# A change to a kernel

A Trainium2 kernel in raw Bass. Each change is traced through the code before it is run; then its result is given, and at the end why.

## The inputs

From the reference program:

~~~python
D_MODEL = 1024
BATCH = 1
SEQ = 512
DEPTH = 2
DEC_BATCH = 1
DEC_SEQ = 512
PAST_LEN = 128
N_MIXERS = 2
N_POOL_LAYERS = (DEPTH + 1) // 2
N_ATTN_LAYERS = DEPTH // 2
POOL_WINDOWS = (2, 4, 8, 16)
N_POOL_GROUPS = len(POOL_WINDOWS)
POOL_GROUP_DIM = D_MODEL // N_POOL_GROUPS
HEAD_DIM = 128
N_HEADS = D_MODEL // HEAD_DIM
N_KV_HEADS = 2
GQA_GROUP = N_HEADS // N_KV_HEADS
QKV_DIM = (N_HEADS + 2 * N_KV_HEADS) * HEAD_DIM
ROPE_AXIS_DIM = HEAD_DIM // 2
ROPE_THETA = 10000.0
GRID_W = 64
Q_BLOCK = 128
D_FF = int(math.ceil(8 * D_MODEL / 3 / 256) * 256)
EPS = 1e-6
kernel_name = "hybrid_pool_gqa_axialrope_encoder"
_drawn_inputs = setup_inputs
def setup_inputs(seed: int = 0) -> dict:
    key = jax.random.key(seed)
    ks = jax.random.split(key, 16)
    f32 = jnp.float32
    nrm = lambda k, shape, s: jax.random.normal(k, shape, f32) * s
    return {
        "x_prompt": nrm(ks[0], (BATCH, SEQ, D_MODEL), 1.0),
        "x_sample": nrm(ks[1], (DEC_BATCH, DEC_SEQ, D_MODEL), 1.0),
        "norm_mix": 1.0 + nrm(ks[2], (DEPTH, D_MODEL), 0.05),
        "norm_ffn": 1.0 + nrm(ks[3], (DEPTH, D_MODEL), 0.05),
        "pool_w": nrm(ks[4], (N_POOL_LAYERS, N_POOL_GROUPS, POOL_GROUP_DIM, POOL_GROUP_DIM), POOL_GROUP_DIM ** -0.5),
        "pool_b": nrm(ks[5], (N_POOL_LAYERS, N_POOL_GROUPS, POOL_GROUP_DIM), 0.02),
        "pool_scale": 1.0 + nrm(ks[6], (N_POOL_LAYERS, D_MODEL), 0.1),
        "attn_w_qkv": nrm(ks[7], (N_ATTN_LAYERS, D_MODEL, QKV_DIM), D_MODEL ** -0.5),
        "attn_q_gain": 1.0 + nrm(ks[8], (N_ATTN_LAYERS, HEAD_DIM), 0.05),
        "attn_k_gain": 1.0 + nrm(ks[9], (N_ATTN_LAYERS, HEAD_DIM), 0.05),
        "attn_w_o": nrm(ks[10], (N_ATTN_LAYERS, N_HEADS * HEAD_DIM, D_MODEL), (N_HEADS * HEAD_DIM) ** -0.5),
        "ffn_w_gate_up": nrm(ks[11], (DEPTH, D_MODEL, 2 * D_FF), D_MODEL ** -0.5),
        "ffn_w_down": nrm(ks[12], (DEPTH, D_FF, D_MODEL), D_FF ** -0.5),
    }
def setup_inputs(seed=0):
    import zlib
    import numpy as np
    out = dict(_drawn_inputs(seed))
    spreads = {}
    factors = {'attn_q_gain': 8.0, 'attn_k_gain': 8.0}
    for name, (base, spread) in spreads.items():
        noise = np.random.default_rng([zlib.crc32(name.encode()), seed]).standard_normal(out[name].shape)
        drawn = base * np.exp(spread * noise) if base else spread * noise
        out[name] = __import__('jax').numpy.asarray(drawn.astype(out[name].dtype))
    for name, factor in factors.items():
        out[name] = (out[name] * factor).astype(out[name].dtype)
    return out
~~~

## The kernel

This version passes the check below. Parts that the changes do not touch are left out, as marked.

~~~python
from contextlib import ExitStack
import concourse.bass as bass
from concourse import mybir
F32 = mybir.dt.float32
F32R = mybir.dt.float32r
ALU = mybir.AluOpType
ACT = mybir.ActivationFunctionType
AX = mybir.AxisListType
P = 128
D = 1024
KC = D // P
T = 512
NB = 2
DFF = 2816
NF = DFF // P
# ... lines 16 to 20 left out
REACH = max(WINDOWS) // 2
# ... lines 22 to 35 left out
G_A11, G_S1, G_S2, G_S4, G_S3, G_A12, G_A22 = range(7)
N_SPLIT = 18 + 5 * (NF - 3)
# ... lines 38 to 40 left out
def build(nc, x_prompt, x_sample, norm_mix, norm_ffn, pool_w, pool_b, pool_scale, w_qkv, q_gain,
          k_gain, w_o, w_gu, w_down, rope_cos, rope_sin, band_tab, y_prompt, y_sample):
    with ExitStack() as ctx:
        base = (nc.sbuf_base + 31) // 32 * 32
        K = 1024
# ... lines 46 to 74 left out
        for layer in range(2):
            H[layer] |= {"T4": o_act, "T3": o_act + 16 * K, "T1": o_ring + 32 * K}
            H[layer] = {k: at(f"h{layer}_{k}", [P, 4, 2, T], F32R, off) for k, off in H[layer].items()}
        f_t4 = at("f_t4", [P, 4, 2, T], F32, o_act)
        f_t3 = at("f_t3", [P, 4, 2, T], F32, o_act + 16 * K)
        f_t2 = [at(f"f_t2_{layer}", [P, 4, 2, T], F32, o_h + (32 * K, 0)[layer]) for layer in range(2)]
# ... lines 81 to 110 left out
        bank = [ctx.enter_context(nc.psum_tensor(f"bank{i}", [P, T], F32)) for i in range(8)]
# ... lines 112 to 115 left out
        def sem(name):
            return ctx.enter_context(nc.semaphore(name))
# ... lines 118 to 126 left out
        w_hi, w_lo = sem("w_hi"), sem("w_lo")
        n_sq, n_acc, n_add, n_ms, n_sqrt = sem("n_sq"), sem("n_acc"), sem("n_add"), sem("n_ms"), sem("n_sqrt")
        n_rstd, n_wide, n_stat = sem("n_rstd"), sem("n_wide"), sem("n_stat")
        n_full, n_hi, n_lo = sem("n_full"), sem("n_hi"), sem("n_lo")
# ... lines 131 to 137 stand in the diff
        t_1, t_2, t_3, t_4 = sem("t_1"), sem("t_2"), sem("t_3"), sem("t_4")
        stored = {k: sem(f"stored_{k}") for k in D_ACT}
        wd_in = {k: [sem(f"wd_in_{k}_{i}") for i in range(NBLK // 2)] for k in wd}
# ... lines 141 to 180 left out
        def add_count(k, r):
            return ADD0[k] + sum(1 for cb in SEQ[k][:r + 1] if cb in DIRECT[k])
        def sq_tile(k, r):
# ... lines 184 to 194 stand in the diff
            return 2 * NF * layer + 2 * i + gate
        def up_raw(layer, i):
            return raw[:, unit(layer, i, 0) % RAW, :]
        def gate_raw(layer, i):
            return raw[:, unit(layer, i, 1) % RAW, :]
        def unit_landed(eng, layer, i, gate):
            n = unit(layer, i, gate)
            eng.wait_ge(fr_in[n % RAW], 16 * (n // RAW + 1))
# ... lines 203 to 225 left out
        def load_gu(q, layer, i, gate):
            n = unit(layer, i, gate)
            if layer == 0 and n < 2:
                q.wait_ge(pw_lo_done, n + 1)
            elif layer == 1 and i < 2 and (i, gate) != (1, 1):
                q.wait_ge(w_lo, N_ATT)
            elif n >= RAW:
                prev = n - RAW - 2 * NF * layer
                c = prev // 2
                q.wait_ge(f_sum, 4 * (NF * layer + c + 1))
                if prev % 2:
                    q.wait_ge(f_lo, split_no(layer, c, G_A22))
                else:
                    q.wait_ge(f_lo, max(split_no(layer, c, G_S3), split_no(layer, c, G_A12)))
# ... lines 240 to 439 left out
        def _(pe):
            def product(out, parts, first, last, done=None):
                n = len(parts)
                for i, (w, m) in enumerate(parts):
                    ins = pe.matmul(out, w, m, start=first and i == 0, stop=last and i == n - 1)
# ... lines 445 to 450 left out
            def columns(src, out, first):
                for i in range(NT):
                    ins = pe.matmul(out[:, i:i + 1], src[:, i * P:(i + 1) * P], ones[:, 0:1],
                                    start=first and i == 0, stop=True, skip_group_check=True)
                return ins
            def spread(cols, first, out):
                for i in range(NT):
                    ins = pe.transpose(out[:, i * P:(i + 1) * P],
                                       cols[:, first + i:first + i + 1].to_broadcast([P, P]), ident[:, :])
                return ins
            def sum_square(k, r, out):
# ... lines 462 to 465 left out
                ins = columns(sq_tile(k, r), out, k == 1 and c == 0)
# ... lines 467 to 470 left out
            def wide(k, b, out):
                pe.wait_ge(n_rstd, 2 * (k - 1) + b + 1)
                spread(n_inv, NT * b, out).then_inc(n_wide, 1)
            pe.wait_ge(ident_made, 2)
            def turn_x(b, chunks):
# ... lines 476 to 478 left out
                for c in chunks:
# ... lines 480 to 488 left out
                    for i in range(NT):
                        ins = pe.transpose(b_down[c % 4][:, i * P:(i + 1) * P], xin[b][:, i, c * P:(c + 1) * P],
                                           ident[:, :])
                    ins.then_inc(x_turned, 1)
            def pool(b, c):
# ... lines 494 to 498 left out
                for i in range(NT):
                    if c == 0:
                        pe.wait_ge(t_norm, NT * b + i + 1)
                    first, last = max(i * P - REACH, 0), min((i + 1) * P + REACH, T)
                    kind = 0 if i == 0 else 2 if i == NT - 1 else 1
                    ins = pe.matmul(bank[q % 3][:, first:last], xrms[b][i // 2][:, i % 2, c * P:(c + 1) * P],
                                    band[:, c // 2, kind, 0:last - first], start=i == 0, stop=i == NT - 1,
                                    skip_group_check=True)
                ins.then_inc(m_band, 1)
# ... lines 508 to 544 left out
            wide(1, 0, bank[3])
# ... lines 546 to 554 left out
            mix(1, 2)
            sum_square(1, 10, bank[3])
            sum_square(1, 11, bank[3])
# ... lines 558 to 570 stand in the diff
                elif k == 5 and i >= 2:
                    pe.wait_ge(c12, n - 1)
                elif k == 5 and i == 1:
                    pe.wait_ge(n_stat, 4 * layer + 2)
                elif k == 6:
                    pe.wait_ge(s_p1, n + 1)
                elif k == 3:
                    pe.wait_ge(s_p5, n + 1)
                elif k == 7:
                    pe.wait_ge(s_u2, n + 1)
# ... lines 581 to 594 stand in the diff
                pe.wait_ge(w2_lo, N_BLOCK * layer + k + 1)
                pe.wait_ge(a2_lo, N_BLOCK * layer + k + 1)
                n = blk_len(k)
                for f in range(n):
                    first = jj == 0 and f == 0
                    for m in range(4):
                        if first and q == 0 and m == 2:
                            pe.wait_ge(c11, NF * (layer + 1))
                        elif first and q == 0 and m == 3:
                            pe.wait_ge(c12, NF * (layer + 1))
                        elif first and q == 1 and m == 3:
                            pe.wait_ge(s_g0, NF * (layer + 1))
                        elif first and q >= 2:
# ... lines 608 to 610 left out
                        for t, (w, h) in enumerate(three(whi, wlo, a2[:, s, f, 0, :], a2[:, s, f, 1, :])):
                            ins = pe.matmul(banks[m][:, :], w, h, start=q in (0, 1, 3) and first and t == 0,
                                            stop=q in (1, 5, 6) and jj == NBLK - 1 and t == 2, skip_group_check=True)
                        if jj == NBLK - 1:
                            ins.then_inc(rows_done, 1)
                if jj < NBLK - 1:
                    ins.then_inc(block_done, 1)
            def turn_y(u):
# ... lines 619 to 624 left out
                for c in range(4):
# ... lines 626 to 629 left out
                    else:
                        src = x[:, 4 + u - 12, T + c * P:T + (c + 1) * P]
                    ins = pe.transpose(bank[u % 4][:, c * P:(c + 1) * P], src, ident[:, :])
# ... lines 633 to 646 stand in the diff
                gate_up(layer, 0, 5)
                gate_up(layer, 2, 2)
                gate_up(layer, 1, 5)
# ... lines 650 to 665 stand in the diff
                        gate_up(layer, i, 2)
                    gate_up(layer, i, 4)
                for b in range(N_BLOCK):
                    if layer == 0 and b == N_BLOCK - NBLK + 2:
                        mean_square(2, 0, bank[1]).then_inc(n_ms, 1)
                    elif layer == 0 and b == N_BLOCK - NBLK + 3:
                        wide(2, 0, bank[1])
# ... lines 673 to 699 left out
            def head_square(p, out, bank_free):
# ... lines 701 to 707 left out
                for i in range(NT):
                    ins = pe.matmul(out[:, i:i + 1], qsq[p % 2][:, i * P:(i + 1) * P], ones[:, 0:1],
                                    start=True, stop=True)
                ins.then_inc(p_ms, 1)
# ... lines 712 to 716 left out
            def values(b, banks, quarter):
# ... lines 718 to 721 left out
                for t in range(2 * (quarter % 2), 2 * (quarter % 2) + 2):
# ... lines 723 to 730 left out
                    for i, (w, m) in enumerate(parts):
                        ins = pe.matmul(out, w, m, start=half == 0 and t % 2 == 0 and i == 0,
# ... lines 733 to 766 left out
            def turn_probs(a, tiles):
                pe.wait_ge(a_prob, 4 * a + 4)
                for sc in tiles:
# ... lines 770 to 774 left out
                    for i in range(4):
                        ins = pe.transpose(b_turn[r % 3][:, i * P:(i + 1) * P], prob[:, i, sc * P:(sc + 1) * P],
# ... lines 777 to 867 left out
        def _(act):
# ... lines 869 to 891 left out
            def root(k, b, src):
                if k > 1 and b == 0:
                    act.wait_ge(n_ms, 2 * k - 3)
                else:
                    act.wait_ge(n_add, add_count(k, KC * (b + 1) - 1))
                nc.scalar.activation(n_inv[:, NT * b:NT * (b + 1)], src[:, 0:NT], ACT.Sqrt, bias=epst[:, 0:1],
                                     scale=1.0 / D).then_inc(n_sqrt, 1)
# ... lines 899 to 906 left out
            def b0_hi(layer, c):
                act.wait_ge(h_full, 16 * layer + c + 1)
                dst = H[layer]["B11" if c < 4 else "B21"]
                nc.scalar.copy(dst[:, c % 4, 0, :], f_t4[:, c % 4, c // 4, :]).then_inc(h_hi, 1)
            def t1_hi(layer, j):
                act.wait_ge(h_t, 8 * layer + j + 1)
                nc.scalar.copy(H[layer]["T1"][:, j, 0, :], f_t2[layer][:, j, 1, :]).then_inc(h_hi, 1)
            def t2_hi(layer, j):
                act.wait_ge(h_t, 8 * layer + 4 + j + 1)
                nc.scalar.copy(H[layer]["T2"][:, j, 0, :], f_t2[layer][:, j, 1, :]).then_inc(h_hi, 1)
            def b22_hi(layer, j):
# ... lines 918 to 929 stand in the diff
                if i >= 1:
                    for q in range(p, p + n):
                        act.wait_ge(d_p[PLACE_USED[q]], NF * layer + i)
                elif layer == 1:
                    act.wait_ge(wo_filled, 13 + (p + n - 1) // 2)
                elif p == G_S2:
                    act.wait_ge(m_filled, 16)
                s = 4 * (NF * layer + i)
                if p in (G_A11, G_A12):
                    unit_landed(act, layer, i, 0)
                    src = up_raw(layer, i)[:, T * (p == G_A12):T * (p == G_A12) + T]
                elif p == G_A22:
                    unit_landed(act, layer, i, 1)
                    src = gate_raw(layer, i)[:, T:2 * T]
                elif p == G_S1:
                    act.wait_ge(f_sum, s + 2)
                    src = gate_raw(layer, i)[:, 0:T]
                elif p == G_S3:
                    act.wait_ge(f_sum, s + 1)
                    src = up_raw(layer, i)[:, 0:n * T]
                else:
                    act.wait_ge(f_sum, s + (3 if p + n - 1 == G_S2 else 4))
                    src = s_tmp[:, p - G_S2:p - G_S2 + n, :]
                dst = ring[:, p, 0, :]
                if n == 2:
                    dst = ring[:, p:p + 2, 0, :]
                    if p == G_S3:
                        src = src.rearrange("p (s t) -> p s t", s=2)
                elif p in (G_S2, G_S4):
                    src = s_tmp[:, p - G_S2, :]
                nc.scalar.copy(dst, src).then_inc(f_hi, 1)
            def snap_p1(layer, i):
                n, j = NF * layer + i, NPAIR * layer + i // 2
                act.wait_ge(d_p[1], n + 1)
# ... lines 964 to 969 left out
            def snap_p5(layer, i):
                n, j = NF * layer + i, NPAIR * layer + i // 2
                act.wait_ge(d_p[5], n + 1)
                if j > 0 and i % 2 == 0:
                    act.wait_ge(stored["T1"], 16 * j)
                    act.wait_ge(t_2, j)
                elif j > 0:
                    act.wait_ge(stored["T2"], 16 * j)
                    act.wait_ge(t_4, j)
                nc.scalar.copy(act_tiles(layer, i)[2][:, :], bank_of(i)[2][:, :]).then_inc(s_p5, 1)
            def snap_u2(layer, i):
                n, j = NF * layer + i, NPAIR * layer + i // 2
                act.wait_ge(d_p[6], n + 1)
# ... lines 983 to 992 left out
            def silu_0(layer, i):
                n = NF * layer + i
                act.wait_ge(d_p[4], n + 1)
                act.wait_ge(act1, n + 1)
                nc.scalar.activation(act_tiles(layer, i)[2][:, :], bank_of(i)[0][:, :], ACT.Silu).then_inc(s_g0, 1)
# ... lines 998 to 1046 left out
            def gained_hi(u):
                act.wait_ge(pw_in[u], 16)
                for j in range(4):
                    part = slice(256 * j, 256 * (j + 1))
                    ins = nc.scalar.activation(pw_hi[:, u, part], raw[:, u, part], ACT.Copy,
                                               scale=vec[:, V_MIX + 4 * u + j:V_MIX + 4 * u + j + 1])
                ins.then_inc(pw_hi_done, 1)
# ... lines 1054 to 1068 left out
            w_split(0, 0, G_A11)
# ... lines 1070 to 1079 left out
            root(1, 0, bank[3])
# ... lines 1081 to 1096 left out
            w_split(0, 0, G_S3, 2)
# ... lines 1098 to 1100 left out
            square(1, 13, x_mixed)
            b0_hi(0, 6)
            b0_hi(0, 7)
            square(1, 14, x_mixed)
# ... lines 1105 to 1153 stand in the diff
                        if i + 1 < NF:
                            load_gu(act, layer, i + 1, 1)
                        w_split(layer, i, G_A22)
                        snap_p1(layer, i)
                        if i + 1 < NF:
# ... lines 1159 to 1168 stand in the diff
                    if i + 1 < NF:
                        w_split(layer, i + 1, G_S3, 2)
                block_hi(layer, 0)
                block_hi(layer, 1)
                silu_0(layer, NF - 1)
# ... lines 1174 to 1190 left out
            root(2, 0, bank[1])
# ... lines 1192 to 1345 left out
            root(3, 0, bank[1])
            keep_wide(3, 0, bank[1])
            for c in range(KC):
# ... lines 1349 to 1352 left out
                if c == 4:
                    w_split(1, 0, G_A11)
                elif c == 5:
                    w_split(1, 0, G_S3, 2)
# ... lines 1357 to 1363 stand in the diff
                if u < 12:
                    i = u // 2 if u < 8 else NT + u - 8
                    nc.scalar.copy(yout[:, i, 0:T], bank[u % 4][:, :]).then_inc(y_act, 1)
# ... lines 1367 to 1381 left out
        def _(dve):
            def split_lo(i):
                dve.wait_ge(w_hi, i + 1)
                nc.vector.tensor_tensor(aw[:, slot(i), 1, :], raw[:, raw_of(i), :],
                                        aw[:, slot(i), 0, :].bitcast(F32), ALU.subtract).then_inc(w_lo, 1)
            def inverse(k, b):
                cols = n_inv[:, NT * b:NT * (b + 1)]
                dve.wait_ge(n_sqrt, 2 * (k - 1) + b + 1)
                nc.vector.reciprocal(cols, cols).then_inc(n_rstd, 1)
# ... lines 1391 to 1398 left out
            def norm_lo(b, c):
                i = KC * b + c
                dve.wait_ge(n_hi, i + 1)
                nc.vector.tensor_tensor(half_lo[b][:, c, :], full_of[b][i % 2][:, :], half_hi[b][:, c, :].bitcast(F32),
                                        ALU.subtract).then_inc(n_lo, 1)
            def b0_full(layer, c):
                dve.wait_ge(n_stat, 4 * layer + 1)
                g = GAIN[2 * layer + 1] + c
                nc.vector.scalar_tensor_tensor(f_t4[:, c % 4, c // 4, :], x[:, c, tok(0)], vec[:, g:g + 1],
                                               stat[0][:, :], ALU.mult, ALU.mult).then_inc(h_full, 1)
            def b0_lo(layer, c):
                dve.wait_ge(h_hi, 28 * layer + c + 1)
                dst = H[layer]["B11" if c < 4 else "B21"]
                nc.vector.tensor_tensor(dst[:, c % 4, 1, :], f_t4[:, c % 4, c // 4, :], dst[:, c % 4, 0, :].bitcast(F32),
                                        ALU.subtract).then_inc(h_lo, 1)
            def b1_full(layer, c):
# ... lines 1415 to 1421 left out
                nc.vector.scalar_tensor_tensor(f_t3[:, c % 4, 1 - c // 4, :], x[:, c, tok(1)], vec[:, g:g + 1],
                                               scale[:, :], ALU.mult, ALU.mult).then_inc(h_full, 1)
            def t1_full(layer, j):
                dve.wait_ge(h_full, 16 * layer + 8 + j + 1)
                nc.vector.tensor_tensor(f_t2[layer][:, j, 1, :], f_t3[:, j, 1, :], f_t4[:, j, 0, :],
                                        ALU.subtract).then_inc(h_t, 1)
            def t1_lo(layer, j):
                dve.wait_ge(h_hi, 28 * layer + 8 + j + 1)
                h = H[layer]["T1"]
                nc.vector.tensor_tensor(h[:, j, 1, :], f_t2[layer][:, j, 1, :], h[:, j, 0, :].bitcast(F32),
                                        ALU.subtract).then_inc(h_lo, 1)
            def t2_full(layer, j):
                dve.wait_ge(h_full, 16 * layer + 12 + j + 1)
                nc.vector.tensor_tensor(f_t2[layer][:, j, 1, :], f_t3[:, j, 0, :], f_t2[layer][:, j, 1, :],
# ... lines 1436 to 1448 stand in the diff
                                        ).then_inc(h_tp, 1)
            def b22_lo(layer, j):
                dve.wait_ge(h_hi, 28 * layer + 16 + j + 1)
                h = H[layer]["B22"]
                nc.vector.tensor_tensor(h[:, j, 1, :], f_t3[:, j, 0, :], h[:, j, 0, :].bitcast(F32),
                                        ALU.subtract).then_inc(h_lo, 1)
            def t3_lo(layer, j):
                dve.wait_ge(h_hi, 28 * layer + 20 + j + 1)
                dve.wait_ge(h_tp, 8 * layer + 4 + j + 1)
                h = H[layer]["T3"]
                nc.vector.tensor_tensor(h[:, j, 1, :], f_t3[:, j, 1, :], h[:, j, 0, :].bitcast(F32),
                                        ALU.subtract).then_inc(h_lo, 1)
            def t4_lo(layer, j):
                dve.wait_ge(h_hi, 28 * layer + 24 + j + 1)
                h = H[layer]["T4"]
                nc.vector.tensor_tensor(h[:, j, 1, :], f_t4[:, j, 1, :], h[:, j, 0, :].bitcast(F32),
                                        ALU.subtract).then_inc(h_lo, 1)
            def w_split(layer, i, p, n=1):
                dve.wait_ge(f_hi, split_no(layer, i, p))
                if p in (G_A11, G_A12):
                    src = up_raw(layer, i)[:, T * (p == G_A12):T * (p == G_A12) + T]
                elif p == G_A22:
                    src = gate_raw(layer, i)[:, T:2 * T]
                elif p == G_S1:
                    src = gate_raw(layer, i)[:, 0:T]
                elif p == G_S3:
                    src = up_raw(layer, i)[:, 0:n * T]
                    if n == 2:
                        src = src.rearrange("p (s t) -> p s t", s=2)
                else:
                    src = s_tmp[:, p - G_S2:p - G_S2 + n, :] if n == 2 else s_tmp[:, p - G_S2, :]
                if n == 2:
                    hi, lo = ring[:, p:p + 2, 0, :], ring[:, p:p + 2, 1, :]
                else:
                    hi, lo = ring[:, p, 0, :], ring[:, p, 1, :]
                nc.vector.tensor_tensor(lo, src, hi.bitcast(F32), ALU.subtract).then_inc(f_lo, 1)
            def add_c11(layer, i):
                n, t = NF * layer + i, act_tiles(layer, i)[0]
                dve.wait_ge(d_p[2], n + 1)
                dve.wait_ge(s_p1, n + 1)
                nc.vector.tensor_tensor(t[:, :], bank_of(i)[1][:, :], t[:, :], ALU.add).then_inc(c11, 1)
            def add_c12(layer, i):
                n, t = NF * layer + i, act_tiles(layer, i)[1]
                dve.wait_ge(d_p[3], n + 1)
                dve.wait_ge(s_u2, n + 1)
                nc.vector.tensor_tensor(t[:, :], bank_of(i)[2][:, :], t[:, :], ALU.add).then_inc(c12, 1)
            def add_c22(layer, i):
                n, t = NF * layer + i, act_tiles(layer, i)[2]
                dve.wait_ge(d_p[7], n + 1)
                dve.wait_ge(s_p5, n + 1)
                nc.vector.tensor_tensor(t[:, :], bank_of(i)[0][:, :], t[:, :], ALU.add).then_inc(c22, 1)
            def hidden_1(layer, i):
                n, t = NF * layer + i, act_tiles(layer, i)
                dve.wait_ge(s_g1, n + 1)
                dve.wait_ge(c12, n + 1)
                nc.vector.tensor_tensor(t[1][:, :], t[2][:, :], t[1][:, :], ALU.mult).then_inc(act1, 1)
            def hidden_0(layer, i):
                n, t = NF * layer + i, act_tiles(layer, i)
                dve.wait_ge(s_g0, n + 1)
                dve.wait_ge(c11, n + 1)
                nc.vector.tensor_tensor(t[0][:, :], t[2][:, :], t[0][:, :], ALU.mult).then_inc(act0, 1)
            def pair_sums(layer, i):
                n, t = NF * layer + i, act_tiles(layer, i)
                dve.wait_ge(act0, n + 1)
                dve.wait_ge(act1, n + 1)
                if i % 2 == 0:
# ... lines 1515 to 1535 stand in the diff
                dve.wait_ge(f_sum, s + 3)
                nc.vector.tensor_tensor(s_tmp[:, 1, :], up[:, T:2 * T], s_tmp[:, 0, :], ALU.subtract
                                        ).then_inc(f_sum, 1)
            def block_lo(layer, k):
# ... lines 1540 to 1542 left out
                nc.vector.tensor_tensor(w2[:, k % 3, 0:n, 1, :], src, w2[:, k % 3, 0:n, 0, :].bitcast(F32),
                                        ALU.subtract).then_inc(w2_lo, 1)
                dve.wait_ge(a2_hi, N_BLOCK * layer + k + 1)
                s = (k + 1) % 3
                nc.vector.tensor_tensor(a2[:, s, 0:n, 1, :], raw2[:, act_slot(layer, k), 0:n, :],
                                        a2[:, s, 0:n, 0, :].bitcast(F32), ALU.subtract).then_inc(a2_lo, 1)
            def down_sum(layer, n):
# ... lines 1550 to 1554 left out
                part = blk(jj)
                if n < 12 and n % 2 == 0:
                    dve.wait_ge(w2_lo, N_BLOCK * layer + jj + 1)
                    dve.wait_ge(wd_in["A21"][jj // 2], 32 * (layer + 1))
                    nc.vector.tensor_tensor(wd["A11"][:, part, :], wd["A11"][:, part, :], wd["A21"][:, part, :],
                                            ALU.subtract).then_inc(s2_sum, 1)
                elif n < 12:
# ... lines 1562 to 1566 left out
                    nc.vector.tensor_tensor(s2_of(jj), wd["A22"][:, part, :], wd["A11"][:, part, :], ALU.subtract
                                            ).then_inc(s2_sum, 1)
                elif n < 18:
                    nc.vector.tensor_tensor(wd["A21"][:, part, :], wd["A21"][:, part, :], wd["A22"][:, part, :],
                                            ALU.add).then_inc(s2_sum, 1)
                else:
                    dve.wait_ge(w2_lo, N_BLOCK * layer + NBLK + jj + 1)
                    dve.wait_ge(s2_sum, done + 2 * jj + 2)
                    nc.vector.tensor_tensor(wd["A12"][:, part, :], wd["A12"][:, part, :], s2_of(jj), ALU.subtract
# ... lines 1576 to 1587 left out
            def pooled_lo(b, c):
                q = KC * b + c
                dve.wait_ge(m_hi, q + 1)
                nc.vector.tensor_tensor(half_lo[b][:, c, :], bank[q % 3][:, :], half_hi[b][:, c, :].bitcast(F32),
                                        ALU.subtract).then_inc(m_lo, 1)
# ... lines 1593 to 1603 left out
            def gained_lo(u):
                dve.wait_ge(pw_hi_done, u + 1)
                for j in range(4):
                    part = slice(256 * j, 256 * (j + 1))
                    ins = nc.vector.scalar_tensor_tensor(
# ... lines 1609 to 1646 left out
            w_split(0, 0, G_A11)
# ... lines 1648 to 1653 left out
            inverse(1, 0)
# ... lines 1655 to 1671 left out
            w_split(0, 0, G_S3, 2)
# ... lines 1673 to 1680 left out
            add_mixed(1, 6)
            add_mixed(1, 7)
            b0_lo(0, 6)
# ... lines 1684 to 1756 stand in the diff
                        hidden_0(layer, i - 1)
                        w_split(layer, i, G_A22)
                        pair_sums(layer, i - 1)
                        if i + 1 < NF:
                            w_split(layer, i + 1, G_A11)
                            block_sums(layer, i + 1)
                    if i + 1 < NF:
                        w_split(layer, i + 1, G_S1)
                    add_c12(layer, i)
                    if i + 1 < NF:
                        w_split(layer, i + 1, G_S2, 2)
                    add_c22(layer, i)
                    hidden_1(layer, i)
                    if i > 2:
                        add_c11(layer, i)
                    if i + 1 < NF:
                        w_split(layer, i + 1, G_S3, 2)
                block_lo(layer, 0)
                block_lo(layer, 1)
                hidden_0(layer, NF - 1)
                pair_sums(layer, NF - 1)
# ... lines 1778 to 1786 left out
            inverse(2, 0)
# ... lines 1788 to 1914 left out
            for a in range(16):
# ... lines 1916 to 1930 left out
                else:
                    splits_after(a - 1)
                    for h in range(4):
                        dve.wait_ge(o1_hi, h + 1)
                        nc.vector.tensor_tensor(o_lo[1][:, h, :], q_of(h, 1), o_hi[1][:, h, :].bitcast(F32),
                                                ALU.subtract).then_inc(o1_split, 1)
# ... lines 1937 to 1951 left out
            for h in range(4, HEADS):
                dve.wait_ge(o1_hi, h + 1)
                nc.vector.tensor_tensor(o_lo[1][:, h, :], q_of(h, 1), o_hi[1][:, h, :].bitcast(F32),
                                        ALU.subtract).then_inc(o1_split, 1)
# ... lines 1956 to 1959 left out
            inverse(3, 0)
            b0_full(1, 0)
            for c in range(1, KC):
# ... lines 1963 to 1967 left out
                if c == 5:
                    w_split(1, 0, G_A11)
                elif c == 6:
# ... lines 1971 to 1979 stand in the diff
                if u < 8:
                    nc.vector.tensor_copy(yout[:, u // 2, T:D], bank[u % 4][:, :]).then_inc(y_dve, 1)
                elif u < 12:
# ... lines 1983 to 2001 left out
        def _(pool):
# ... lines 2003 to 2009 left out
            def add_squares(k, r):
# ... lines 2011 to 2017 left out
                nc.gpsimd.tensor_tensor(out=stat[b][:, :], in0=stat[b][:, :], in1=sqr[i % 2][:, :],
                                        op=ALU.add).then_inc(n_acc, 1)
            def block_sums_13(layer, i):
                up, gate = up_raw(layer, i), gate_raw(layer, i)
                unit_landed(pool, layer, i, 0)
                unit_landed(pool, layer, i, 1)
                pool.wait_ge(f_lo, split_no(layer, i, G_A11))
                nc.gpsimd.tensor_tensor(out=up[:, 0:T], in0=up[:, 0:T], in1=gate[:, 0:T], op=ALU.subtract
                                        ).then_inc(f_sum, 1)
                nc.gpsimd.tensor_tensor(out=gate[:, 0:T], in0=gate[:, 0:T], in1=gate[:, T:2 * T], op=ALU.add
                                        ).then_inc(f_sum, 1)
            def block_sums_24(layer, i):
                up, gate = up_raw(layer, i), gate_raw(layer, i)
                s = 4 * (NF * layer + i)
                if i >= 1:
                    pool.wait_ge(f_lo, split_no(layer, i - 1, G_S4))
# ... lines 2034 to 2093 left out
def tables():
# ... lines 2095 to 2105 left out
    for g, w in enumerate(WINDOWS):
        for kind, i in enumerate((0, 1, NT - 1)):
            first = max(i * P - REACH, 0)
# ... lines 2109 to 2133 left out
~~~

## The check

Each version is built for the chip and then run in the instruction-level simulator with its race detector on. The run must end, and the outputs must be finite and agree with the reference within bounds. A version can fail by a data race, a semaphore race, a deadlock, NaN or inf, wrong values, a read of memory that it has not written, or a refusal by the build. The simulator fills memory that was never written with NaN and refuses most reads of bytes that still belong to an earlier tile.

## Change 1, to the kernel above

~~~diff
--- before.py
+++ after.py
@@ -131,7 +131,8 @@
         m_band, m_hi, m_lo, m_filled, m_x = sem("m_band"), sem("m_hi"), sem("m_lo"), sem("m_filled"), sem("m_x")
         fr_in = [sem(f"fr_in{i}") for i in range(RAW)]
         f_sum, f_hi, f_lo = sem("f_sum"), sem("f_hi"), sem("f_lo")
-        h_full, h_t, h_tp, h_hi, h_lo = sem("h_full"), sem("h_t"), sem("h_tp"), sem("h_hi"), sem("h_lo")
+        h_full, h_d, h_t, h_tp = sem("h_full"), sem("h_d"), sem("h_t"), sem("h_tp")
+        h_hi, h_lo = sem("h_hi"), sem("h_lo")
         d_p = {k: sem(f"d_p{k}") for k in range(1, 8)}
         s_p1, s_p5, s_u2, s_g0, s_g1 = sem("s_p1"), sem("s_p5"), sem("s_u2"), sem("s_g0"), sem("s_g1")
         c11, c12, c22, act0, act1 = sem("c11"), sem("c12"), sem("c22"), sem("act0"), sem("act1")
@@ -184,11 +185,11 @@
             return sq_ring[k][(add_count(k, r) - ADD0[k] - 1) % len(sq_ring[k])]
         def last_of(k, b):
             return max(i for i, cb in enumerate(SEQ[k]) if cb[1] == b and cb not in DIRECT[k])
-        EARLY = {0: (1, 3, 5, 5, 2, 2, 4), 1: (6, 10, 11, 12, 13, 7, 14), 2: (8, 15, 16, 16, 17, 9, 18)}
+        EARLY = {0: (1, 3, 9, 9, 2, 2, 4), 1: (5, 10, 11, 12, 13, 6, 15), 2: (7, 14, 16, 16, 18, 8, 19)}
         def split_no(layer, i, p):
             if i < 3:
                 return N_SPLIT * layer + EARLY[i][p]
-            return N_SPLIT * layer + 19 + 5 * (i - 3) + (0, 1, 2, 2, 3, 3, 4)[p]
+            return N_SPLIT * layer + 19 + 5 * (i - 3) + (-2 if i == 3 else 0, 1, 2, 2, 3, 3, 4)[p]
         def bank_of(i):
             return g_bank[2 if i == 2 else i % 2]
         def unit(layer, i, gate):
@@ -558,13 +559,15 @@
             mix(1, 3)
             sum_square(1, 12, bank[3])
             sum_square(1, 13, bank[3])
-            def gate_up(layer, i, k):
+            def gate_up(layer, i, k, js=range(4)):
                 n = NF * layer + i
                 p, moving, where = {1: (G_A11, "B11", 0), 2: (G_A12, "B21", 1), 3: (G_S4, "B22", 2), 4: (G_A22, "T4", 0),
                                     5: (G_S1, "T1", 2), 6: (G_S2, "T2", 0), 7: (G_S3, "T3", 0)}[k]
                 out = bank_of(i)[where]
                 h = H[layer][moving]
-                if k == 1 and i >= 3:
+                if 0 not in js:
+                    pass
+                elif k == 1 and i >= 3:
                     pe.wait_ge(s_g0, NF * layer + (1 if i == 4 else i - 1))
                 elif k == 2 and i >= 3:
                     pe.wait_ge(c11, NF * layer + (1 if i == 4 else i - 1))
@@ -581,14 +584,15 @@
                 elif k == 4:
                     pe.wait_ge(c22, n + 1)
                 pe.wait_ge(f_lo, split_no(layer, i, p))
-                for j in range(4):
+                for j in js:
                     if i == 0:
                         pe.wait_ge(h_lo, 28 * layer + 4 * ("B11", "B21", "T1", "T2", "B22", "T3", "T4").index(moving) + j + 1)
                     whi, wlo = ring[:, p, 0, j * P:(j + 1) * P], ring[:, p, 1, j * P:(j + 1) * P]
                     for t, (w, m) in enumerate(three(whi, wlo, h[:, j, 0, :], h[:, j, 1, :])):
                         ins = pe.matmul(out[:, :], w, m, start=k in (1, 2, 5) and j == 0 and t == 0,
                                         stop=k in (2, 3, 4) and j == 3 and t == 2, skip_group_check=True)
-                ins.then_inc(d_p[k], 1)
+                if 3 in js:
+                    ins.then_inc(d_p[k], 1)
             def down_block(layer, k):
                 q, jj = k // NBLK, k % NBLK
                 banks = d_bank[0 if q in (0, 2, 4, 6) else 1]
@@ -633,14 +637,16 @@
                 ins.then_inc(y_turned, 1)
             def swiglu(layer):
                 k = 2 * layer + 1
-                gate_up(layer, 0, 1)
+                first = 3 if layer == 0 else 2
+                gate_up(layer, 0, 1, range(first))
                 if layer == 0:
                     sum_square(1, 14, bank[3])
                 else:
                     mean_square(3, 1, bank[3])
                 sum_square(k, 15, bank[3])
+                gate_up(layer, 0, 1, range(first, 4))
+                wide(k, 1, bank[5])
                 gate_up(layer, 0, 2)
-                wide(k, 1, bank[5])
                 gate_up(layer, 1, 1)
                 gate_up(layer, 1, 2)
                 gate_up(layer, 2, 1)
@@ -650,16 +656,18 @@
                 gate_up(layer, 0, 6)
                 gate_up(layer, 0, 3)
                 gate_up(layer, 1, 6)
+                gate_up(layer, 1, 3)
                 gate_up(layer, 0, 7)
-                gate_up(layer, 1, 3)
                 gate_up(layer, 0, 4)
                 gate_up(layer, 1, 7)
                 gate_up(layer, 1, 4)
                 for i in range(2, NF):
-                    if i > 2:
+                    if i > 3:
                         gate_up(layer, i, 1)
                     gate_up(layer, i, 5)
                     gate_up(layer, i, 6)
+                    if i == 2:
+                        gate_up(layer, 3, 1)
                     gate_up(layer, i, 3)
                     gate_up(layer, i, 7)
                     if i > 2:
@@ -918,12 +926,12 @@
                 act.wait_ge(h_full, 16 * layer + 12 + j + 1)
                 nc.scalar.copy(H[layer]["B22"][:, j, 0, :], f_t3[:, j, 0, :]).then_inc(h_hi, 1)
             def t3_hi(layer, j):
-                act.wait_ge(h_tp, 8 * layer + 4 + j + 1)
+                act.wait_ge(h_tp, 8 * layer + j + 1)
                 act.wait_ge(h_lo, 28 * layer + 16 + j + 1)
                 act.wait_ge(h_t, 8 * layer + 4 + j + 1)
                 nc.scalar.copy(H[layer]["T3"][:, j, 0, :], f_t3[:, j, 1, :]).then_inc(h_hi, 1)
             def t4_hi(layer, j):
-                act.wait_ge(h_tp, 8 * layer + j + 1)
+                act.wait_ge(h_tp, 8 * layer + 4 + j + 1)
                 nc.scalar.copy(H[layer]["T4"][:, j, 0, :], f_t4[:, j, 1, :]).then_inc(h_hi, 1)
             PLACE_USED = {G_A11: 1, G_S1: 5, G_S2: 6, G_S4: 3, G_S3: 7, G_A12: 2, G_A22: 4}
             def w_split(layer, i, p, n=1):
@@ -1105,49 +1113,52 @@
             square(1, 15, x_mixed)
             w_split(0, 0, G_S1)
             w_split(0, 0, G_A22)
-            w_split(0, 0, G_S2, 2)
             def swiglu(layer):
                 k = 2 * layer + 1
+                root(k, 1, bank[3])
                 snap_p1(layer, 0)
-                root(k, 1, bank[3])
                 w_split(layer, 1, G_A11)
+                t1_hi(layer, 0)
                 w_split(layer, 1, G_A12)
-                t1_hi(layer, 0)
+                t1_hi(layer, 1)
                 snap_p1(layer, 1)
                 w_split(layer, 2, G_A11)
-                for j in range(1, 4):
-                    t1_hi(layer, j)
+                t1_hi(layer, 2)
+                t1_hi(layer, 3)
                 act.wait_ge(h_full, 16 * layer + 12)
                 keep_wide(k, 1, bank[5])
                 w_split(layer, 2, G_A12)
                 snap_p1(layer, 2)
                 t2_hi(layer, 0)
+                w_split(layer, 0, G_S2, 2)
+                t2_hi(layer, 1)
                 snap_p5(layer, 0)
                 w_split(layer, 1, G_S1)
-                for j in range(1, 4):
-                    t2_hi(layer, j)
+                t2_hi(layer, 2)
+                t2_hi(layer, 3)
                 for j in range(4):
                     b22_hi(layer, j)
                 snap_p5(layer, 1)
                 snap_u2(layer, 0)
                 w_split(layer, 1, G_S2)
+                w_split(layer, 1, G_S4)
                 for j in range(4):
                     t3_hi(layer, j)
-                w_split(layer, 1, G_S4)
                 snap_u2(layer, 1)
                 for j in range(4):
                     t4_hi(layer, j)
+                w_split(layer, 1, G_S3)
                 silu_1(layer, 0)
-                w_split(layer, 1, G_S3)
-                silu_0(layer, 0)
+                w_split(layer, 2, G_S1)
                 w_split(layer, 1, G_A22)
                 silu_1(layer, 1)
-                w_split(layer, 2, G_S1)
+                w_split(layer, 2, G_S2, 2)
+                silu_0(layer, 0)
                 silu_0(layer, 1)
-                w_split(layer, 2, G_S2, 2)
+                w_split(layer, 3, G_A11)
+                snap_p5(layer, 2)
                 w_split(layer, 2, G_S3)
                 w_split(layer, 2, G_A22)
-                w_split(layer, 3, G_A11)
                 for i in range(2, NF):
                     if i > 2:
                         silu_0(layer, i - 1)
@@ -1159,10 +1170,13 @@
                             w_split(layer, i + 1, G_A11)
                         if i + 2 < NF:
                             load_gu(act, layer, i + 2, 0)
-                    snap_p5(layer, i)
-                    if i + 1 < NF:
-                        w_split(layer, i + 1, G_S1)
+                    if i > 2:
+                        snap_p5(layer, i)
+                        if i + 1 < NF:
+                            w_split(layer, i + 1, G_S1)
                     snap_u2(layer, i)
+                    if i == 2:
+                        w_split(layer, 3, G_S1)
                     if i + 1 < NF:
                         w_split(layer, i + 1, G_S2, 2)
                     silu_1(layer, i)
@@ -1357,7 +1371,6 @@
                 elif c == 6:
                     w_split(1, 0, G_S1)
             w_split(1, 0, G_A22)
-            w_split(1, 0, G_S2, 2)
             swiglu(1)
             def copy_y(u):
                 act.wait_ge(y_turned, u + 1)
@@ -1436,13 +1449,17 @@
                                         ALU.subtract).then_inc(h_t, 1)
             def t2_lo(layer, j):
                 dve.wait_ge(h_hi, 28 * layer + 12 + j + 1)
-                dve.wait_ge(h_tp, 8 * layer + j + 1)
                 h = H[layer]["T2"]
                 nc.vector.tensor_tensor(h[:, j, 1, :], f_t2[layer][:, j, 1, :], h[:, j, 0, :].bitcast(F32),
                                         ALU.subtract).then_inc(h_lo, 1)
+            def d_full(layer, j):
+                dve.wait_ge(h_full, 16 * layer + 4 + j + 1)
+                nc.vector.tensor_tensor(f_t4[:, j, 1, :], f_t4[:, j, 1, :], f_t4[:, j, 0, :], ALU.subtract
+                                        ).then_inc(h_d, 1)
             def t4_full(layer, j):
-                dve.wait_ge(h_t, 8 * layer + 4 + j + 1)
-                nc.vector.tensor_tensor(f_t4[:, j, 1, :], f_t4[:, j, 1, :], f_t2[layer][:, j, 1, :], ALU.subtract
+                dve.wait_ge(h_d, 4 * layer + j + 1)
+                dve.wait_ge(h_tp, 8 * layer + j + 1)
+                nc.vector.tensor_tensor(f_t4[:, j, 1, :], f_t4[:, j, 1, :], f_t3[:, j, 1, :], ALU.subtract
                                         ).then_inc(h_tp, 1)
             def t3_full(layer, j):
                 nc.vector.tensor_tensor(f_t3[:, j, 1, :], f_t3[:, j, 0, :], f_t3[:, j, 1, :], ALU.subtract
@@ -1515,21 +1532,24 @@
                     nc.vector.tensor_tensor(t[2][:, :], t[0][:, :], t[1][:, :], ALU.subtract).then_inc(t_1, 1)
                     return
                 e, j = act_tiles(layer, i - 1), NPAIR * layer + i // 2
-                nc.vector.tensor_tensor(e[0][:, :], t[0][:, :], e[0][:, :], ALU.subtract).then_inc(t_3, 1)
                 dve.wait_ge(t_1, j + 1)
                 nc.vector.tensor_tensor(t[2][:, :], t[0][:, :], e[2][:, :], ALU.subtract).then_inc(t_2, 1)
+                nc.vector.tensor_tensor(e[0][:, :], t[0][:, :], e[0][:, :], ALU.subtract).then_inc(t_3, 1)
                 dve.wait_ge(t_2, j + 1)
                 dve.wait_ge(stored["B11"], 16 * (j + 1))
                 nc.vector.tensor_tensor(e[1][:, :], t[1][:, :], t[2][:, :], ALU.subtract).then_inc(t_4, 1)
-            def block_sums(layer, i):
+            def block_sums(layer, i, part=None):
                 up, gate = up_raw(layer, i), gate_raw(layer, i)
                 s = 4 * (NF * layer + i)
-                unit_landed(dve, layer, i, 0)
-                unit_landed(dve, layer, i, 1)
-                dve.wait_ge(f_lo, split_no(layer, i, G_A11))
-                dve.wait_ge(f_sum, s)
-                nc.vector.tensor_tensor(up[:, 0:T], up[:, 0:T], gate[:, 0:T], ALU.subtract).then_inc(f_sum, 1)
-                nc.vector.tensor_tensor(gate[:, 0:T], gate[:, 0:T], gate[:, T:2 * T], ALU.add).then_inc(f_sum, 1)
+                if part != 1:
+                    unit_landed(dve, layer, i, 0)
+                    unit_landed(dve, layer, i, 1)
+                    dve.wait_ge(f_lo, split_no(layer, i, G_A11))
+                    dve.wait_ge(f_sum, s)
+                    nc.vector.tensor_tensor(up[:, 0:T], up[:, 0:T], gate[:, 0:T], ALU.subtract).then_inc(f_sum, 1)
+                    nc.vector.tensor_tensor(gate[:, 0:T], gate[:, 0:T], gate[:, T:2 * T], ALU.add).then_inc(f_sum, 1)
+                if part == 0:
+                    return
                 dve.wait_ge(f_lo, split_no(layer, i - 1, G_S4))
                 dve.wait_ge(f_sum, s + 1)
                 nc.vector.tensor_tensor(s_tmp[:, 0, :], gate[:, T:2 * T], up[:, 0:T], ALU.subtract).then_inc(f_sum, 1)
@@ -1684,73 +1704,76 @@
             b0_lo(0, 7)
             w_split(0, 0, G_S1)
             w_split(0, 0, G_A22)
-            w_split(0, 0, G_S2, 2)
+            inverse(1, 1)
+            for j in range(4):
+                d_full(0, j)
             def swiglu(layer):
-                inverse(2 * layer + 1, 1)
-                w_split(layer, 1, G_A11)
-                w_split(layer, 1, G_A12)
                 b1_full(layer, 0)
                 t1_full(layer, 0)
+                w_split(layer, 1, G_A11)
                 b1_full(layer, 1)
                 t1_full(layer, 1)
                 t1_lo(layer, 0)
-                add_c11(layer, 0)
+                w_split(layer, 1, G_A12)
                 b1_full(layer, 2)
                 t1_full(layer, 2)
+                t1_lo(layer, 1)
                 w_split(layer, 2, G_A11)
-                t1_lo(layer, 1)
                 b1_full(layer, 3)
                 t1_full(layer, 3)
                 t1_lo(layer, 2)
                 t1_lo(layer, 3)
                 w_split(layer, 2, G_A12)
-                add_c11(layer, 1)
                 b1_full(layer, 4)
                 t2_full(layer, 0)
-                t4_full(layer, 0)
                 b1_full(layer, 5)
                 t2_full(layer, 1)
-                t4_full(layer, 1)
                 t2_lo(layer, 0)
-                w_split(layer, 1, G_S1)
+                w_split(layer, 0, G_S2, 2)
                 b1_full(layer, 6)
                 t2_full(layer, 2)
-                t4_full(layer, 2)
                 t2_lo(layer, 1)
+                w_split(layer, 1, G_S1)
                 b1_full(layer, 7)
                 t2_full(layer, 3)
-                t4_full(layer, 3)
                 t2_lo(layer, 2)
                 t2_lo(layer, 3)
-                add_c11(layer, 2)
                 for j in range(4):
                     b22_lo(layer, j)
+                w_split(layer, 1, G_S2)
+                t3_full(layer, 0)
+                t3_full(layer, 1)
+                w_split(layer, 1, G_S4)
+                t3_full(layer, 2)
+                t3_full(layer, 3)
                 for j in range(4):
-                    t3_full(layer, j)
-                w_split(layer, 1, G_S2)
-                for j in range(4):
+                    t4_full(layer, j)
                     t3_lo(layer, j)
+                t4_lo(layer, 0)
+                add_c22(layer, 0)
+                for j in range(1, 4):
+                    t4_lo(layer, j)
+                w_split(layer, 1, G_S3)
+                block_sums(layer, 2, 0)
+                w_split(layer, 2, G_S1)
+                w_split(layer, 1, G_A22)
                 add_c12(layer, 0)
-                w_split(layer, 1, G_S4)
-                for j in range(4):
-                    t4_lo(layer, j)
-                add_c22(layer, 0)
-                w_split(layer, 1, G_S3)
+                add_c22(layer, 1)
+                block_sums(layer, 2, 1)
+                w_split(layer, 2, G_S2, 2)
+                hidden_1(layer, 0)
+                add_c11(layer, 0)
+                hidden_0(layer, 0)
+                pair_sums(layer, 0)
                 add_c12(layer, 1)
-                hidden_1(layer, 0)
-                hidden_0(layer, 0)
-                w_split(layer, 1, G_A22)
-                pair_sums(layer, 0)
-                add_c22(layer, 1)
                 hidden_1(layer, 1)
-                block_sums(layer, 2)
-                w_split(layer, 2, G_S1)
+                add_c11(layer, 1)
                 hidden_0(layer, 1)
-                w_split(layer, 2, G_S2, 2)
+                pair_sums(layer, 1)
+                w_split(layer, 3, G_A11)
                 w_split(layer, 2, G_S3)
-                pair_sums(layer, 1)
                 w_split(layer, 2, G_A22)
-                w_split(layer, 3, G_A11)
+                add_c11(layer, 2)
                 block_sums(layer, 3)
                 for i in range(2, NF):
                     if i > 2:
@@ -1971,9 +1994,13 @@
                     w_split(1, 0, G_S3, 2)
                 elif c == 7:
                     w_split(1, 0, G_S1)
+                    d_full(1, 0)
+                    d_full(1, 1)
             b0_lo(1, KC - 1)
             w_split(1, 0, G_A22)
-            w_split(1, 0, G_S2, 2)
+            inverse(3, 1)
+            d_full(1, 2)
+            d_full(1, 3)
             swiglu(1)
             def copy_y(u):
                 dve.wait_ge(y_turned, u + 1)
~~~

### Trace

Step 1. Hunks in order.
- New semaphore `h_d`.
- `EARLY` and `split_no` are renumbered, with -2 for `(3, G_A11)`.
- `gate_up` gains `js`, which skips the bank wait without 0 and `d_p` without 3.
- PE `swiglu`: product (0,1) is split around the square sums, `wide` precedes (0,2), (1,3) precedes (0,7), and (3,1) goes inside trip i=2.
- ACT: `t3_hi`/`t4_hi` exchange `h_tp` values; `root` first; S2,2 of unit 0 later; the prologue is reordered; `snap_p5(2)` and S1 of unit 3 move.
- DVE: `t2_lo` loses its `h_tp` wait. `d_full` is new and `t4_full` has new inputs.
- DVE: t_2 precedes t_3, and `block_sums` is splittable.
- DVE: the prologue is reordered, `inverse` and `d_full` precede `swiglu`, and layer 1 is matched.

Step 2. Do the split numbers match both queues?
ACT order: A11(0)1, S3,2(0)2, S1(0)3, A22(0)4, A11(1)5, A12(1)6, A11(2)7, A12(2)8, S2,2(0)9, S1(1)10, S2(1)11, S4(1)12, S3(1)13, S1(2)14, A22(1)15, S2,2(2)16, A11(3)17, S3(2)18, A22(2)19.
DVE `w_split` calls give the identical list. `EARLY` is `(1,3,9,9,2,2,4)`, `(5,10,11,12,13,6,15)`, `(7,14,16,16,18,8,19)`, and A11(3)=19-2=17. Then S1(3)=20, S2,2=21, S3=22, A22=23, A11(4)=24, as in the formula. The layer total is 23+5*18=113, and `N_SPLIT`=18+95=113, so layer 1 starts at 114.

Step 3. Is T4 still the same value? `b0_full` puts B11 in `f_t4[j,0]` and B21 in `f_t4[j,1]`. `b1_full` puts B12 in `f_t3[j,1]` and B22 in `f_t3[j,0]`. Old: B21-(B22-(B12-B11)). New: (B21-B11)-(B22-B12). These are equal.

Step 4. In-place and aliased bytes. `d_full(j)` overwrites B21, whose readers are `b0_hi(4+j)` and `b0_lo(4+j)`. `b0_lo` waits `h_hi` and precedes `d_full` on DVE in layer 0. In layer 1 `d_full(1,0)` and `(1,1)` run at c=7; the lo calls inside that loop are left out, while `b0_lo(1, KC - 1)` after the loop fits a lag of one. The Trainium skill warns that a VectorE read-after-write on one engine needs a semaphore: `d_full` waits `h_full` 4+j+1, and `t4_full` waits `h_d` and `h_tp`.
H "T4" shares o_act with `f_t4`. `t4_hi(j)` overwrites B11; it waits `h_tp` 4+j+1, which follows `d_full(j)`. H "T3" shares o_act+16K with `f_t3`. `t3_lo(j)` overwrites `f_t3[j,1]`, which `t4_full(j)` reads; its wait `h_tp >= 8 * layer + 4 + j + 1` is that very `t4_full`, issued just before. `t3_hi` overwrites B22 after `h_lo` 16+j+1, `h_t` 4+j+1 and `h_tp` j+1, covering every reader.
`t2_lo` dropped its wait because `t4_full` no longer reads `f_t2`.

Step 5. Other counts. `h_tp`: t3_full 1..4, then t4_full 5..8. `h_hi`/`h_lo`: b0 8, T1 12, T2 16, B22 20, T3 24, T4 28, same on both engines; `t4_lo(0)` comes after all `t3_lo`. `h_t` and `h_full` run in index order.

Step 6. Does the split product break? `start` occurs only at j=0,t=0, and `d_p[1]` increments once, with 3 in js. Between the parts PE writes bank[3]; the old order had the finished P1 already standing across those writes, so P1's bank is another one. Products 3 and 7 of unit 1 follow unit 0's in PE order, so omitting h waits for i=1 is covered.

Step 7. Does `s_tmp` survive? Unit 0's sums stay until split 9. Pool's unit 1 overwrite waits `split_no(layer, 0, G_S4)`=9. DVE `block_sums(2,1)` waits 12 and `f_sum` 9, and `block_sums(3)` waits 16. `f_sum` for unit 2 goes 9,10 (part 0), 11,12 (part 1). S1(2) on ACT waits 10, provided before DVE blocks on f_hi 14.

Step 8. Raw slots. The layer 1 load of (1,1) must give prev=3-RAW≥0 to find a key in `EARLY`, so RAW is at most 3; 3 fits. Then (2,up) waits f_lo 4, (2,gate) waits 13, (3,up) waits 15, (3,gate) waits 18. First uses: A11(2)=7; `block_sums(2,0)` after 13; A11(3)=17; `block_sums(3)` after 19. All are satisfiable. A slot is released after its last read: unit 1 gate A22=15 > S1=10, and unit 2 up S3=18 > A12=8.

Step 9. Deadlock walk. PE `wide` needs `root(1,1)`, then `inverse`; ACT reaches root after split 4, DVE after `b0_lo`. S2(1) needs d_p[6]≥1: PE (0,6) needs split 9, `s_p1`, T2. S4(1) needs d_p[3]≥1: PE (0,3) needs `s_p5`≥1 and B22 lo, both earlier. For its `h_tp` wait `t3_hi` needs only t3_full. `add_c22(0)` needs (0,7): T3 lo, `s_u2`≥1, and (1,3) with split 12; none needs T4 lo. (0,4) then needs c22≥1 and the later `t4_lo` calls. A22(1) needs d_p[4]≥1, available.
`add_c22(1)` needs (1,7) with split 13. `silu_1(1)` follows, then S2,2(2), `silu_0(0)` after `hidden_1(0)`, `silu_0(1)` after `hidden_1(1)`. PE (3,1) needs s_g0≥2 and split 17; A11(3) on ACT needs d_p[1]≥3, already given by (2,1). (2,5) needs c12≥1. No cycle.

Step 10. `snap_p5(2)` now precedes S3(2)=18 and waits `stored["T1"]`≥16 and t_2≥1. `pair_sums(1)` on DVE precedes A11(3) and waits `stored["B11"]`≥16. If one queue placed the load of (3,gate), waiting f_lo 18, ahead of those stores, a cycle would form. The queues' orders are left out. The printed lines give no such order. In the earlier version the same DVE wait preceded A22(2), so at least the load of (4,up) did not stand in front of the B11 store.
Similarly, Pool's wait for 9 would matter only if the load of (2,up) stood behind it; that order is left out too.

Step 11. Trip i=2: `snap_u2(2)`, S1(3)=20 with d_p[5]≥3, `add_c12(2)` after (2,3), which has `s_p5`≥3; S2,2(3); `add_c22(2)` after (2,7); then (2,4). Trip i=3: (3,5) has c12≥2, (3,6) has `snap_p1(3)`, (3,2) has c11≥2 from the moved `add_c11(1)`. The last trip is unchanged. Late `add_c11(0)` reads `bank_of(0)[1]`, whose next writer (4,2) waits c11≥1.

Step 12. t_2 before t_3: t_2 reads t[0] and e[2], t_3 writes e[0]; independent. t_4 still waits t_2.

Step 13. No printed line yields a fault. The riskiest new access is `t3_lo` overwriting `f_t3[j,1]`, which `t4_full` now reads; the `h_tp` 4+j+1 wait closes it. What remains is a possible hang through the unprinted DMA queue order. A pass is forecast.

Verdict before the run: it passes the check (chance of passing: 80 in 100).

### Result

The version passed the check. It also gave the right result on a Trainium2 chip.

## Why change 1 passed

A near version deadlocked:

~~~text
DeadlockException: Deadlock detected!
simulate(): machine quiescent with 8 timeline(s) still parked — deadlock:
  Core 0: DVE waits for ACT, ACT waits for DVE.
  Core 0: DVE is stuck at I-13762 (TensorTensor, kernel.py:1501): f_hi (Sem151) is 16 and must be >= 17. ACT I-10505 (TensorCopy, kernel.py:968) would add 1, but comes 2 instructions after I-10502, where ACT is stuck; 209 more instructions would add to it.
  Core 0: ACT is stuck at I-10502 (TensorCopy, kernel.py:987): t_2 (Sem177) is 0 and must be >= 1. DVE I-13791 (TensorTensor, kernel.py:1537) would add 1, but comes 18 instructions after I-13762, where DVE is stuck; 21 more instructions would add to it.
[cut]
~~~

From that version to this one (the hunks that bear on the fault; 2 others are left out):

~~~diff
--- before.py
+++ after.py
@@ -186,9 +186,9 @@
         def last_of(k, b):
             return max(i for i, cb in enumerate(SEQ[k]) if cb[1] == b and cb not in DIRECT[k])
-        EARLY = {0: (1, 3, 9, 9, 2, 2, 4), 1: (5, 10, 11, 12, 13, 6, 15), 2: (7, 14, 16, 16, 17, 8, 18)}
+        EARLY = {0: (1, 3, 9, 9, 2, 2, 4), 1: (5, 10, 11, 12, 13, 6, 15), 2: (7, 14, 16, 16, 18, 8, 19)}
         def split_no(layer, i, p):
             if i < 3:
                 return N_SPLIT * layer + EARLY[i][p]
-            return N_SPLIT * layer + 19 + 5 * (i - 3) + (0, 1, 2, 2, 3, 3, 4)[p]
+            return N_SPLIT * layer + 19 + 5 * (i - 3) + (-2 if i == 3 else 0, 1, 2, 2, 3, 3, 4)[p]
         def bank_of(i):
             return g_bank[2 if i == 2 else i % 2]
@@ -1155,9 +1155,9 @@
                 w_split(layer, 2, G_S2, 2)
                 silu_0(layer, 0)
+                silu_0(layer, 1)
+                w_split(layer, 3, G_A11)
                 snap_p5(layer, 2)
                 w_split(layer, 2, G_S3)
-                silu_0(layer, 1)
                 w_split(layer, 2, G_A22)
-                w_split(layer, 3, G_A11)
                 for i in range(2, NF):
                     if i > 2:
@@ -1768,12 +1768,12 @@
                 add_c12(layer, 1)
                 hidden_1(layer, 1)
-                w_split(layer, 2, G_S3)
                 add_c11(layer, 1)
                 hidden_0(layer, 1)
+                pair_sums(layer, 1)
+                w_split(layer, 3, G_A11)
+                w_split(layer, 2, G_S3)
                 w_split(layer, 2, G_A22)
-                w_split(layer, 3, G_A11)
                 add_c11(layer, 2)
                 block_sums(layer, 3)
-                pair_sums(layer, 1)
                 for i in range(2, NF):
                     if i > 2:
~~~

The easiest place to break was the early `snap_p5(layer, 2)` on ACT. With i=2 its j is 1 in layer 0, so it runs `act.wait_ge(stored["T1"], 16 * j)` and `act.wait_ge(t_2, j)`. The only source of that `t_2` is `pair_sums(layer, 1)` on DVE.

In the near version DVE issued `w_split(layer, 2, G_S3)` first, numbered 17 there, and `pair_sums(layer, 1)` later. ACT issued `snap_p5(layer, 2)` before its own half of that split. The message shows exactly this: I-13762 wants `f_hi` 17 and has 16, while I-10502 wants `t_2` 1 and has 0. The providers are I-10505, 2 instructions on, and I-13791, 18 on.

Here DVE issues `pair_sums(layer, 1)` before splits 17 and 18. Its `hidden_0(layer, 1)` waits for `s_g0`, which `silu_0(layer, 1)` gives; ACT now issues that ahead of the snapshot, together with split 17. Moving only the DVE lines would leave `s_g0` behind the snapshot, a cycle again (not run).

The deciding rule comes from code and message: each engine waits in its own stream, so a wait must not stand before an increment that its own provider needs. The ACT and DVE queues are strict FIFO in the Trainium skill as well. The chip run also gave the right result.

The trace in hindsight. The forecast was right. Steps 9 and 10 come nearest to what decided it: step 9 has `silu_0(1)` after `hidden_1(1)`, and step 10 says that "`pair_sums(1)` on DVE precedes A11(3)". Neither step says that `silu_0(1)` stands before the snapshot on ACT, which the diff shows and on which the pass depends. Step 13 then named `t3_lo` as the riskiest access instead of this wait.

The recount gives splits 1 to 19, 17 for A11(3), 113 per layer, `h_tp` 1 to 8, and `f_sum` 9 to 12 for unit 2, as written.

Step 6 inferred the bank of P1 from the old order; steps 4, 8 and 10 rested partly on left-out lines: the layer 1 lag, `RAW`, and the DMA queue order. The pass settles step 10's doubt: no load blocks the T1 or B11 store in the simulated run.

To carry over. When a snapshot that waits for another engine's sums is moved earlier in one engine's order, list what that engine must issue for those sums to be made (here `silu_0` and the high halves of splits) and check that all of it stands before the snapshot.
